# A change to a kernel

A Trainium2 kernel in Tile. Each change is traced through the code before it is run; then its result is given, and at the end why.

## The inputs

From the reference program:

~~~python
D_MODEL = 1024
BATCH = 1
SEQ = 512
DEPTH = 2
GRID_W = 64
ROPE_THETA = 10000.0
Q_BLOCK = 128
NORM_EPS = 1e-6
BRANCH = D_MODEL // 2
D_MIX = 4 * BRANCH
SSM_HEAD = 64
SSM_HEADS = BRANCH // SSM_HEAD
SSM_GROUPS = 2
SSM_STATE = 128
SSM_CHUNK = 128
D_CONV = 5
SSM_CONV_CH = BRANCH + 2 * SSM_GROUPS * SSM_STATE
RWKV_HEAD = 64
RWKV_HEADS = BRANCH // RWKV_HEAD
RWKV_RANK = 64
RWKV_SHIFT_CH = 3 * BRANCH + 2 * RWKV_RANK
RWKV_GN_EPS = 64e-5
DIFF_HEADS = 4
DIFF_HEAD = BRANCH // (2 * DIFF_HEADS)
GQA_HEAD = 128
GQA_Q_HEADS = BRANCH // GQA_HEAD
GQA_KV_HEADS = 2
PROJ_SIZES = (
    BRANCH, SSM_CONV_CH, 2 * SSM_HEADS,
    RWKV_SHIFT_CH, BRANCH,
    BRANCH, BRANCH, BRANCH, BRANCH,
    BRANCH, GQA_KV_HEADS * GQA_HEAD, GQA_KV_HEADS * GQA_HEAD, BRANCH,
)
D_IN_PROJ = sum(PROJ_SIZES)
kernel_name = "hymba_style_bidir_ssd_rwkv7_diffattn_axialgqa"
_first_inputs = setup_inputs
_narrow_inputs = setup_inputs
~~~

The reference program's inputs, by name, type and shape:

~~~text
x: float32 [1, 512, 1024]
pre_norm_w: float32 [2, 1024]
post_norm_w: float32 [2, 1024]
w_in: float32 [2, 1024, 7312]
w_out: float32 [2, 2048, 1024]
conv_w: float32 [2, 5, 1024]
conv_b: float32 [2, 1024]
ssm_a_log: float32 [2, 2, 8]
ssm_dt_bias: float32 [2, 2, 8]
ssm_d: float32 [2, 8]
ssm_norm_w: float32 [2, 512]
rwkv_mu: float32 [2, 2, 1664]
rwkv_w0: float32 [2, 2, 512]
rwkv_w2: float32 [2, 2, 64, 512]
rwkv_a0: float32 [2, 512]
rwkv_a2: float32 [2, 64, 512]
rwkv_k_k: float32 [2, 512]
rwkv_k_a: float32 [2, 512]
rwkv_r_k: float32 [2, 8, 64]
rwkv_ln_w: float32 [2, 512]
rwkv_ln_b: float32 [2, 512]
diff_lambda: float32 [2, 4, 64]
diff_norm_w: float32 [2, 128]
gqa_q_norm_w: float32 [2, 128]
gqa_k_norm_w: float32 [2, 128]
~~~

## The kernel

This version passes the check below. Parts that the changes do not touch are left out, as marked.

~~~python
import math
from contextlib import ExitStack
import numpy as np
import concourse.bass as bass
import concourse.tile as tile
from concourse import mybir
from concourse._compat import with_exitstack
F32 = mybir.dt.float32
F32R = mybir.dt.float32r
AF = mybir.ActivationFunctionType
ALU = mybir.AluOpType
AX = mybir.AxisListType.X
PSUM = bass.MemoryType.PSUM
DRAM = bass.MemoryType.DRAM
DEPTH = 2
L = 512
D = 1024
EPS = 1e-6
GN_EPS = 64e-5
CDEC = math.exp(-0.5)
LN2 = math.log(2.0)
F_P0 = 0.92
F_SV = 2.0
F_MG = 2.5
F_CH = 3.5
F_GN = 19.48
# ... lines 27 to 31 left out
RATIO = 0.93
C_LAG = 5
F_B0 = 10.3
N_RS = 5
N_LAG = 1
END = 0.98
C_ID = 0
C_RMASK = 128
C_RST64 = 256
C_ONE = C_RST64 + 128
C_ZERO = C_ONE + 1
C_GNEPS = C_ONE + 3
C_RNB = C_ONE + 4
C_KN = C_ONE + 5
C_NHALF = C_ONE + 7
C_NOM = C_NHALF + 16
C_TH = C_NOM + 64
C_I64 = C_TH + 7
C_N = C_I64 + 64
C_MNEG = C_N
C_RST128 = C_N + 256
C_ROT = C_N + 768
C_CEN = C_ROT + 576
C_MEAN = C_CEN + 128
C_E = C_MEAN + 128
C_ALL = C_E + 32
V_MUF, V_MUB, V_W0, V_A0, V_KK, V_KA, V_RK, V_LNW, V_LNB, V_CW, V_CB = 0, 13, 26, 34, 38, 42, 46, 50, 54, 58, 98
V_N = 106
R_SSM, R_D, R_DN, R_LAM, R_PRE, R_POST = 0, 512, 520, 904, 1160, 2184
@with_exitstack
def trunk(ctx: ExitStack, tc: tile.TileContext, x_in, win, wwd, wdt, wout, w2a, cols, rows, sscal, consts, out, dbg=None,
          depth=DEPTH):
    nc = tc.nc
    V, G, S, PE, SY = nc.vector, nc.gpsimd, nc.scalar, nc.tensor, nc.sync
    def mm(o, lhsT, rhs, start, stop, skip=False):
        PE.matmul(o, lhsT, rhs, start=start, stop=stop, skip_group_check=skip)
    ctx0 = ExitStack()
    cpool = ctx.enter_context(tc.tile_pool(name="const", bufs=1))
    lpool = ctx.enter_context(tc.tile_pool(name="layer", bufs=1))
    hpool = ctx.enter_context(tc.tile_pool(name="hT", bufs=1))
    wpool = ctx.enter_context(tc.tile_pool(name="w", bufs=2))
    dpool = ctx.enter_context(tc.tile_pool(name="dram", bufs=1, space=DRAM))
    warm = lpool.tile([128, 2], F32, name="warm")
    V.memset(warm[:, 0:1], 0.0)
    S.activation(warm[:, 1:2], warm[:, 0:1], AF.Exp)
    npool = ctx0.enter_context(tc.tile_pool(name="np", bufs=2))
    xts = []
    def load_x(tt):
        xts.append(npool.tile([128, D], F32, tag="xt", name="xt", bufs=4))
        SY.dma_start(out=xts[tt], in_=x_in[tt * 128:tt * 128 + 128, :])
    load_x(0)
    cst = cpool.tile([128, C_N], F32, name="cst")
# ... lines 84 to 92 left out
    cr = cpool.tile([128, 288], F32R, name="cr")
    cen2, mean2, selE = cr[:, 0:128], cr[:, 128:256], cr[:, 256:272]
    x_dram = dpool.tile([L, D], F32, name="x_dram")
    y_dram = [dpool.tile([128, L], F32, name=f"y_dram{n}") for n in range(12)]
    def tap(name, ap, dst=None):
        if dbg is not None and name in dbg:
            SY.dma_start(out=dbg[name] if dst is None else dst(dbg[name]), in_=ap)
    def rstd(pool, ss, n, inv, eps, mul=None, tag="rstd"):
        v = pool.tile([128, n], F32, tag=tag + "v", name=tag + "v")
        V.tensor_scalar(v, ss, inv, eps, op0=ALU.mult, op1=ALU.add)
        r = pool.tile([128, n], F32, tag=tag + "r", name=tag + "r")
        G.tensor_tensor(r, v, nhalf[:, 0:n], op=ALU.pow)
        if mul is not None:
            r2 = pool.tile([128, n], F32, tag=tag + "m", name=tag + "m")
            V.tensor_scalar(r2, r, mul, None, op0=ALU.mult)
            return r2
        return r
    def load_w(src, n=512):
        wf = wpool.tile([128, n], F32, tag="wf", name="wf", bufs=3)
        SY.dma_start(out=wf, in_=src)
        return wf
    def split_w(src, pool=wpool, n=""):
        wf = load_w(src)
        hi = pool.tile([128, 512], F32R, tag="whi" + n, name="whi", bufs=1 if n else 4)
        lo = pool.tile([128, 512], F32R, tag="wlo" + n, name="wlo", bufs=1 if n else 4)
        S.activation(hi, wf, AF.Copy)
        G.tensor_tensor(lo, wf, hi.bitcast(F32), op=ALU.subtract)
        return hi, lo
    hT = {}
    def pre_norm(xt, tt, lay, pool, pspool, tag):
        sq = pool.tile([128, D], F32, tag="sq", name="sq", bufs=1)
        ss = pool.tile([128, 1], F32, tag="ss", name="ss")
        S.activation(sq, xt, AF.Square, accum_out=ss)
        r = rstd(pool, ss, 1, 1.0 / D, EPS, tag="pn")
        h = pool.tile([128, D], F32, tag="h", name="h")
        V.scalar_tensor_tensor(h, xt, r[:, 0:1], lay["pre"], op0=ALU.mult, op1=ALU.mult)
        for q in range(2):
            ps = pspool.tile([128, 4, 128], F32, tag=tag, name="trp")
# ... lines 131 to 135 left out
    def load_layer(i):
        lay = {}
        c = lpool.tile([128, V_N], F32, tag="cols", name="cols")
        SY.dma_start(out=c, in_=cols[i])
        ssc = lpool.tile([64, 2], F32, tag="ssc", name="ssc")
        SY.dma_start(out=ssc, in_=sscal[i])
        lay["cols"], lay["ssc"] = c, ssc
        dv = lpool.tile([128, 46], F32, tag="dv", name="dv")
# ... lines 144 to 149 left out
    def load_row(i, off, n, pool, tag):
        t = pool.tile([128, n], F32, tag=tag, name=tag, bufs=1)
        SY.dma_start(out=t, in_=rows[i:i + 1, off:off + n].to_broadcast([128, n]))
        return t
    def proj_cm(i, g, ps, consume):
        banks = [ps.tile([128, L], F32, tag="pj", name="pjc") for _ in range(2)]
        for kq in range(4):
# ... lines 157 to 166 left out
            yield 2.6 if kq == 3 else -2.6
    def low_rank(pw, ws, tt):
        if tt % 2 == 0:
            return
        tk = slice(tt * 128 - 128, tt * 128 + 128)
        for k in range(8):
            hi, lo = ws[k // 4]
            sl = slice((k % 4) * 128, (k % 4) * 128 + 128)
            mm(pw[:, tk], hi[:, sl], hT["hi"][:, k, tk], k == 0 and tt == 1, False, True)
            mm(pw[:, tk], hi[:, sl], hT["lo"][:, k, tk], False, False, True)
            mm(pw[:, tk], lo[:, sl], hT["hi"][:, k, tk], False, k == 7 and tt == 3, True)
    def proj_early(i, g, ps, consume):
        ws = [split_w(win[i, g, :, kq * 512:(kq + 1) * 512]) for kq in range(4)]
        for tt in range(4):
            tk = slice(tt * 128, tt * 128 + 128)
            if tt % 2 == 0:
                bank = ps.tile([128, 2, 256], F32, tag="pj", name="pje")
# ... lines 184 to 193 left out
    def proj_tm(i, g, ps, consume):
        banks = [ps.tile([128, 2, 256], F32, tag="pj", name="pjt") for _ in range(2)]
        for kq in range(4):
            hi, lo = split_w(win[i, g, :, kq * 512:(kq + 1) * 512])
            for b in range(2):
                for t in range(2):
                    tk = slice((2 * b + t) * 128, (2 * b + t) * 128 + 128)
                    for k in range(2):
                        kk = kq * 2 + k
                        sl = slice(k * 256, k * 256 + 256)
                        o = banks[b][:, t, :]
                        mm(o, hT["hi"][:, kk, tk], hi[:, sl], kk == 0 and t == 0, False, True)
                        mm(o, hT["lo"][:, kk, tk], hi[:, sl], False, False, True)
                        mm(o, hT["hi"][:, kk, tk], lo[:, sl], False, kk == 7 and t == 1, True)
                if kq == 3:
                    consume(b, banks[b])
            yield 2.6 if kq == 3 else -2.6
    def rwkv(i, lay, pw, ps, rp, fill):
        c, dv = lay["cols"], lay["dv"]
        def lerp(raw, n, d, dst):
            t = rp.tile([128, L], F32, tag="tmp", name="lt", bufs=3)
            S.activation(t, raw[:, 1:513], AF.Identity, scale=dv[:, 13 * d + n:13 * d + n + 1])
            mu = c[:, V_MUF + 13 * d + n:V_MUF + 13 * d + n + 1]
            if d == 0:
                V.scalar_tensor_tensor(dst, raw[:, 0:512], mu, t, op0=ALU.mult, op1=ALU.add)
            else:
                V.scalar_tensor_tensor(dst[:, ::-1], raw[:, 2:514], mu, t, op0=ALU.mult, op1=ALU.add)
        def raw_tile(psum):
            raw = rp.tile([128, 514], F32, tag="raw", name="raw", bufs=3)
            G.memset(raw[:, 0:1], 0.0)
            G.memset(raw[:, 513:514], 0.0)
            S.activation(raw[:, 1:513], psum, AF.Copy)
            return raw
        raw = raw_tile(pw)
        low = [rp.tile([128, L], F32, tag=f"low{d}", name=f"low{d}") for d in range(2)]
# ... lines 229 to 232 left out
        def block_mm(o, m, src):
            hi = rp.tile([128, L], F32R, tag="bh", name="bh")
            lo = rp.tile([128, L], F32R, tag="bl", name="bl")
            S.activation(hi, src, AF.Copy)
            G.tensor_tensor(lo, src, hi.bitcast(F32), op=ALU.subtract)
            mm(o, m, hi, True, False)
            mm(o, m, lo, False, True)
        AR = rp.tile([128, 3, 2, 8, 64], F32, tag="AR", name="AR")
        raws = {}
        def project_rk(j):
            raws[j] = rw = {}
            def take(cc, bank):
                rw["rk"[cc]] = raw_tile(bank)
            yield from proj_cm(i, 2 * j, ps, take)
        def project_vg(j):
            rw = raws[j]
            def take(cc, bank):
                if cc == 0:
                    rw["v"] = raw_tile(bank)
                else:
                    g2 = rp.tile([128, L], F32, tag="gate", name="gate", bufs=2)
                    S.activation(g2, bank, AF.Tanh, scale=0.5)
                    V.scalar_tensor_tensor(g2, g2, 1.0, bank, op0=ALU.add, op1=ALU.mult)
                    rw["g"] = g2
            yield from proj_cm(i, 2 * j + 1, ps, take)
        sts = {}
        def prep(j):
# ... lines 260 to 262 left out
            w2 = rp.tile([128, 256], F32, tag="w2", name="w2")
            SY.dma_start(out=w2, in_=w2a[i, j])
            s["a"], s["r"] = Aa, Ar = AR[:, 0], AR[:, 1 + j % 2]
            s["lamC"] = lamC = rp.tile([128, 2, 8], F32, tag="lamC", name="lamC", bufs=2)
            s["bon"] = bon = rp.tile([128, L], F32, tag="bon", name="bon", bufs=2)
            def col(base):
                return c[:, base + j:base + j + 1]
            def dcol(base):
                return dv[:, base + j:base + j + 1]
            tm = lambda nm, tag="tmp", bufs=3: rp.tile([128, L], F32, tag=tag, name=nm, bufs=bufs)
            v3 = lambda t: t.rearrange("p (c t) -> p c t", c=8)
            for d in range(2):
# ... lines 275 to 278 left out
                p1 = ps.tile([128, L], F32, tag="g", name="p1")
                mm(p1, w2[0:64, d * 128:d * 128 + 128], low[d][0:64, :], True, True)
                yield
                p3 = ps.tile([128, L], F32, tag="g", name="p3")
# ... lines 283 to 295 left out
                p2 = ps.tile([128, L], F32, tag="g", name="p2")
# ... lines 297 to 300 left out
                lam = rp.tile([128, 8, 65], F32, tag="lam", name="lam")
                G.memset(lam[:, :, 0:1], 1.0)
                S.activation(lam[:, :, 1:65], v3(cs), AF.Exp, scale=-0.5 * CDEC)
                il = rp.tile([128, 8, 64], F32, tag="il", name="il")
# ... lines 305 to 314 left out
                BK = rp.tile([128, 2, 8, 64], F32, tag="BK", name="BK", bufs=2)
# ... lines 316 to 327 left out
                if d == 0:
                    fill.finish()
                v = tm("lv", "lv", 2)
                lerp(rw["v"], 8 + j, d, v)
                s["v"].append(v)
                if d == 1 and j < 3:
                    fill.push(project_rk(j + 1))
                rk = tm("rk")
                V.scalar_tensor_tensor(rk, r, col(V_RK), kp, op0=ALU.mult, op1=ALU.mult)
                p4 = ps.tile([128, L], F32, tag="g", name="p4")
# ... lines 338 to 346 left out
        AT = [rp.tile([128, 2, 2, 4, 2, 64], F32, tag=f"AT{n}", name=f"AT{n}") for n in range(2)]
        VT = rp.tile([128, 2, 2, 4, 64], F32, tag="VT", name="VT")
        half = [slice(0, 64), slice(64, 128)]
        each = [(cp, e, p) for cp in range(4) for e in range(2) for p in range(2)]
        every = [(d, cp, e, p) for d in range(2) for cp, e, p in each]
        ba, br = AT[0][:, :, :, :, 0, :], AT[0][:, :, :, :, 1, :]
        ka, kr = AT[1][:, :, :, :, 0, :], AT[1][:, :, :, :, 1, :]
        def banks(tags, shape, nm):
            return [ps.tile(shape, F32, tag=t, name=nm) for t in tags]
        G2, C2 = ("g", "g"), ("ch0", "ch1")
# ... lines 357 to 359 left out
        tokens = lambda nm, tag: rp.tile([128, 2, 2, 4, 64], F32, tag=tag, name=nm, bufs=1)
        flat = lambda t: t.rearrange("p d c t -> p (d c) t")
        def products(j, m, tags=G2):
            ar = AR[:, 0:2 + j % 2:1 + j % 2]
            for d in range(2):
                BK = sts[j]["BK"][d]
                pa = banks(tags, [128, 4, 128], "pa")
                for cp, e, p in each:
                    mm(pa[e][half[p], cp, :].rearrange("p (a t) -> p a t", a=2), BK[half[e], m, 2 * cp + p, :],
                       ar[half[e], :, d, 2 * cp + p, :], True, True)
                for e in range(2):
                    V.tensor_tensor(AT[m][:, e, d].rearrange("p c a t -> p c (a t)"), pa[e],
                                    rmask.unsqueeze(1).to_broadcast([128, 4, 128]), op=ALU.mult)
                yield
        def turned(src, nm):
            pt = ps.tile([128, 4, 128], F32, tag="g", name=nm)
            for cp in range(4):
                PE.transpose(pt[:, cp, :], src[:, cp * 128:cp * 128 + 128], ident)
            return pt.rearrange("p c (e k) -> p e c k", e=2)
        chans = lambda t: t.rearrange("p c t -> p (c t)")
        def by_tokens(j):
            s = sts[j]
            yield from products(j, 1)
            s["KT"], s["A"] = tokens("KT", "kt"), tokens("A", "ta")
            for d in range(2):
                S.activation(VT[:, :, d], turned(s["v"][d], "pv5"), AF.Copy)
                S.activation(s["KT"][:, :, d], turned(chans(s["BK"][d][:, 1]), "pk5"), AF.Copy)
                yield
                S.activation(s["A"][:, :, d], turned(chans(s["a"][:, d]), "pa5"), AF.Copy)
                yield
        def norm(j, ys):
            col = lambda base: c[:, base + j:base + j + 1]
            pc = ps.tile([128, L], F32, tag="g", name="pc")
            block_mm(pc, cen2, ys)
            yield
            sqc = rp.tile([128, L], F32, tag="tmp", name="sqc", bufs=3)
            S.activation(sqc, pc, AF.Square)
            pv = ps.tile([128, L], F32, tag="g", name="pv")
            block_mm(pv, mean2, sqc)
            yield
            rs = rp.tile([128, L], F32, tag="tmp", name="rs", bufs=3)
# ... lines 401 to 407 left out
            SY.dma_start(out=y_dram[j], in_=rs)
            tap("yb", rs, lambda a: a[:, j * 128:j * 128 + 128].rearrange("t c -> c t"))
            yield
        class Ahead:
            def __init__(self):
                self.gens = []
            def __call__(self, n=1):
                for _ in range(n):
                    while self.gens and next(self.gens[0], self) is self:
                        self.gens.pop(0)
            def finish(self):
                while self.gens:
                    self()
# ... lines 421 to 427 left out
        fill.credit = 0.0
        fill.scale = END * 299.5 / (4 * (15 * F_SV + 9 * F_MG + 7 * F_CH) + F_GN)
# ... lines 430 to 432 left out
        for j in range(4):
# ... lines 434 to 441 left out
            def step(n, us):
                ahead(n)
                fill(us)
            sv = rp.tile([128, 1536], F32, tag="sv", name="sv", bufs=1)
# ... lines 446 to 448 left out
            DT, DN = tokens("DT", "dt"), tokens("DN", "dn")
# ... lines 450 to 459 left out
            for jj in range(15):
                step(1, F_SV)
                n = 15 - jj
                ot = rp.tile([128, 64], F32, tag="ot", name="ot", bufs=1)
# ... lines 464 to 473 left out
            Mp = tokens("Mp", "sv")
            pm = banks(G2, [128, 8, 64], "pm")
            for d, cp, e, p in every:
                mm(pm[e][half[p], 4 * d + cp, :], ba[half[p], e, d, cp, :], DN[half[p], e, d, cp, :], True, True)
            S.activation(flat(Mp[:, 0]), pm[0], AF.Copy)
            V.tensor_copy(flat(Mp[:, 1]), pm[1])
# ... lines 480 to 482 left out
            for n in range(3):
                ph = banks(C2, [128, 8, 64], "ph")
                for e in range(2):
                    for d in range(2):
                        for cp in range(4):
                            for p in range(2):
                                mm(ph[e][half[p], 4 * d + cp, :], Mp[half[p], e, d, cp, :],
                                   (DN if n else DT)[half[p], e, d, cp, :], True, True)
                    V.tensor_tensor(flat(DN[:, e]), ph[e], flat(DT[:, e]), op=ALU.add)
                step(1, F_MG)
            TT, KT, A = DN, s["KT"], s["A"]
            X0 = tokens("X0", "sv")
            px = banks(G2, [128, 8, 64], "px")
            for d, cp, e, p in every:
                mm(px[e][half[p], 4 * d + cp, :], ka[half[p], e, d, cp, :], VT[half[p], e, d, cp, :], True, True)
            S.activation(flat(X0[:, 0]), px[0], AF.Copy)
            V.tensor_copy(flat(X0[:, 1]), px[1])
            step(1, F_MG)
            U0 = tokens("U0", "dt")
            pu = banks(C2, [128, 8, 64], "pu")
            for d, cp, e, p in every:
                mm(pu[e][half[p], 4 * d + cp, :], TT[half[p], e, d, cp, :], X0[half[p], e, d, cp, :], True, True)
            S.activation(flat(U0[:, 0]), pu[0], AF.Copy)
            V.tensor_copy(flat(U0[:, 1]), pu[1])
            pw = banks(G2, [128, 8, 64], "pw")
            for d, cp, e, p in every:
                mm(pw[e][half[p], 4 * d + cp, :], TT[half[p], e, d, cp, :], A[half[p], e, d, cp, :], True, True)
            step(1, F_MG)
            Q = rp.tile([128, 2, 8, 64], F32, tag="sv", name="Q", bufs=1)
            pq = banks(C2, [128, 8, 64], "pq")
            for n, (d, cp, e, p) in enumerate(every):
                mm(pq[p][half[e], 4 * d + cp, :], KT[half[p], e, d, cp, :], VT[half[p], e, d, cp, :], n < 4, False, True)
            for d, cp, e, p in every:
                mm(pq[p][half[e], 4 * d + cp, :], ba[half[p], e, d, cp, :], U0[half[p], e, d, cp, :], False, True, True)
            for p in range(2):
                V.tensor_tensor(Q[:, :, p::2], pq[p].rearrange("p (d c) v -> p d c v", d=2),
                                lamC[:, :, p::2].unsqueeze(3).to_broadcast([128, 2, 4, 64]), op=ALU.mult)
            W = tokens("W", "kt")
            S.activation(flat(W[:, 0]), pw[0], AF.Copy)
            V.tensor_copy(flat(W[:, 1]), pw[1])
            step(1, F_MG)
            P = rp.tile([128, 2, 8, 64], F32, tag="dn", name="P", bufs=1)
            R = rp.tile([128, 2, 8, 64], F32, tag="ta", name="R", bufs=1)
            for d in range(2):
                pp = banks(C2 if d else G2, [128, 4, 128], "pp")
                for cp, e, p in each:
                    mm(pp[p][half[e], cp, :].rearrange("p (a t) -> p a t", a=2), W[half[p], e, d, cp, :],
                       AT[0][half[p], e, d, cp, :, :], True, True)
                for p in range(2):
                    V.tensor_tensor(P[:, d, p::2, :], pp[p][:, :, 0:64], id64.unsqueeze(1).to_broadcast([128, 4, 64]),
# ... lines 533 to 535 left out
            Y0 = rp.tile([128, 2, 4, 64], F32, tag="kt", name="Y0", bufs=1)
            for d in range(2):
                py = banks(C2 if d else G2, [128, 4, 64], "py")
                for n, (lhs, rhs, (cp, e, p)) in enumerate((l, r, x) for l, r in ((VT, kr), (U0, br)) for x in each):
                    mm(py[p ^ d][half[e], 3 - cp if d else cp, :], lhs[half[p], e, d, cp, :],
                       rhs[half[p], e, d, cp, ::1 - 2 * d], n < 4, False, True)
                for b in range(2):
                    if d:
# ... lines 544 to 546 left out
            yb = ps.tile([128, L], F32, tag="yb", name="yb")
            nought(yb, True)
            St = [Q[:, d, 0, :] for d in range(2)]
            for cc in range(1, 8):
# ... lines 551 to 555 left out
                for d in range(2):
                    if cc < 7:
                        bk = ps.tile([128, 8, 64], F32, tag=f"ch{d}", name=f"bk{d}")
                        for e in range(2):
                            mm(bk[half[e], 0, :], P[half[e], d, cc, :], St[d][half[e]], True, True)
                        Sn[d] = rp.tile([128, 64], F32, tag=f"S{d}", name=f"S{d}", bufs=2)
                        V.scalar_tensor_tensor(Sn[d], bk[:, 0, :], lamC[:, d, cc:cc + 1], Q[:, d, cc, :],
                                               op0=ALU.mult, op1=ALU.add)
                    for e in range(2):
                        mm(yb[half[e], rev(d, cc)], St[d][half[e]], R[half[e], d, cc, ::1 - 2 * d], False, True, True)
                St = Sn
                step(2, F_CH)
            ahead.finish()
            ys = rp.tile([128, L], F32, tag="tmp", name="ys", bufs=3)
            for b in range(2):
                sl = lambda t: t.rearrange("p (c b t) -> p c b t", c=4, b=2)[:, :, b, :]
                V.tensor_tensor(sl(ys), sl(yb), Y0[:, b], op=ALU.add)
        for _ in norm(3, ys):
            fill(F_GN / 4)
        fill.scale = 1.0
    def ssd(i, lay, ps, sp, op, yA, fill, more):
        c, ssc = lay["cols"], lay["ssc"]
        rws = load_row(i, R_SSM, 520, sp, "srow")
        rst = sp.tile([64, L], F32, tag="of", name="rst", bufs=2)
        SY.dma_start(out=rst, in_=consts[0:64, C_RST128:C_RST128 + 512])
        mneg = sp.tile([128, 256], F32, tag="mneg", name="mneg")
# ... lines 582 to 584 left out
        for h, tag in enumerate(("whi", "wlo")):
            w = wpool.tile([128, 512], F32R, tag=tag, name=tag, bufs=4).rearrange("p (k a n) -> p k a n", k=4, a=2)
            S.activation(w[:, :, 0, :], wf[:, h], AF.Copy)
            G.tensor_tensor(w[:, :, 1, :], wf[:, h], w.bitcast(F32)[:, :, 0, :], op=ALU.subtract)
            ws.append(w.rearrange("p k a n -> p k (a n)"))
        fill.settle()
        pd = ps.tile([128, L], F32, tag="pj", name="pjd")
        for k in range(8):
            mm(pd, ws[k // 4][:, k % 4, :], hT["hi"][:, k, :], k == 0, False)
            mm(pd, ws[k // 4][:, k % 4, :], hT["lo"][:, k, :], False, k == 7)
        st = lambda nm, tag: sp.tile([64, L], F32, tag=tag, name=nm, bufs=1 if tag == "y" else 2)
# ... lines 596 to 605 left out
        an = sp.tile([64, 1], F32, tag="an", name="an")
# ... lines 607 to 613 left out
        acs = sp.tile([128, L], F32R, tag="acs", name="acs")
# ... lines 615 to 626 left out
        colT = sp.tile([128, 3, 4, 64], F32, tag="colT", name="colT")
        for n, src in enumerate((ac, dt, dec)):
            pcx = ps.tile([128, 4, 64], F32, tag="g", name="pcx")
# ... lines 630 to 632 left out
        exT = sp.tile([128, 4, 64], F32, tag="exT", name="exT")
        S.activation(exT, colT[:, 0], AF.Exp)
        gr = [{}, {}]
        def project(g):
            gr[g]["cv"] = cv = {}
            def conv(ct, bank):
                raw = sp.tile([128, 516], F32, tag="craw", name="craw", bufs=2)
# ... lines 640 to 642 left out
                acc = sp.tile([128, L], F32, tag="cacc", name="cacc", bufs=2)
# ... lines 644 to 647 left out
                cvt = sp.tile([128, L], F32, tag=f"cv{len(cv)}", name="cv", bufs=1 + (ct >= 6))
# ... lines 649 to 653 left out
            gr[g]["zs"] = zs = op.tile([128, 4, 256], F32, tag="zs", name="zs", bufs=2)
            def take_z(b, bank):
                z = zs[:, 2 * b:2 * b + 2, :]
                S.activation(z, bank, AF.Tanh, scale=0.5)
                V.scalar_tensor_tensor(z, z, 1.0, bank, op0=ALU.add, op1=ALU.mult)
            yield from proj_tm(i, 10 + 3 * g, ps, take_z)
            gr[g]["xs"] = xs = sp.tile([128, 4, 256], F32, tag="xs", name="xs", bufs=2)
            gr[g]["bt"] = bt = sp.tile([128, 4, 128], F32, tag="bt", name="bt", bufs=2)
            for n, ct in enumerate((2 * g, 2 * g + 1, 4 + g)):
                pxt = ps.tile([128, 4, 128], F32, tag="g", name="pxt")
# ... lines 664 to 667 left out
            gr[g]["gT"] = gT = sp.tile([128, 4, 128], F32, tag="gT", name="gT", bufs=2)
            pg = ps.tile([128, 4, 128], F32, tag="g", name="pg")
# ... lines 670 to 677 left out
        for g in range(2):
# ... lines 679 to 682 left out
            etot = sp.tile([128, 2, 4, 4], F32, tag="etot", name="etot")
            y = sp.tile([128, 4, 256], F32, tag="y", name="y")
            yd = None
            for h in range(4):
                ex = []
                for d in range(2):
                    ri = d * 8 + 4 * g + h
                    pr = ps.tile([128, L], F32, tag="g", name="prow")
# ... lines 691 to 693 left out
                    ar = sp.tile([128, 4, 128], F32, tag="ar", name="ar", bufs=2)
# ... lines 695 to 707 left out
                mt = sp.tile([128, 4, 128], F32, tag="mt", name="mt", bufs=2)
                V.tensor_tensor(mt, ex[1], gT, op=ALU.mult)
                fill(F_S2)
                if h % 2 == 0:
                    yd = ps.tile([128, 4, 2, 64], F32, tag="g", name="yd")
# ... lines 713 to 716 left out
            H = [[None] * 4, [None] * 4]
            for step in range(3):
                stp = ps.tile([128, 2, 256], F32, tag="g", name="stp")
                for d in range(2):
# ... lines 721 to 723 left out
                    xd = sp.tile([128, 4, 64], F32, tag="xd", name="xd", bufs=2)
# ... lines 725 to 727 left out
                    hn = sp.tile([128, 256], F32, tag=f"H{d}{step}", name="H")
                    if step == 0:
                        V.tensor_copy(hn, stp[:, d, :])
                    else:
                        G.tensor_tensor(hn.rearrange("p (h v) -> p h v", h=4),
                                        H[d][ch].rearrange("p (h v) -> p h v", h=4),
                                        etot[:, d, ch, :].unsqueeze(2).to_broadcast([128, 4, 64]), op=ALU.mult)
                        V.tensor_tensor(hn, hn, stp[:, d, :], op=ALU.add)
                    H[d][nx] = hn
                fill(F_S3)
            for ch in range(4):
                po = ps.tile([128, 2, 256], F32, tag="g", name="po")
                ds = [d for d in range(2) if H[d][ch] is not None]
                for d in ds:
                    mm(po[:, d, :], cv[6 + g][:, ch * 128:ch * 128 + 128], H[d][ch], True, True)
                of = sp.tile([128, 2, 256], F32, tag="of", name="of", bufs=2)
                for d in ds:
                    row = 32 * d + 4 * g
                    V.tensor_tensor(of[:, d, :].rearrange("p (h v) -> p h v", h=4),
                                    po[:, d, :].rearrange("p (h v) -> p h v", h=4),
                                    exT[:, ch, row:row + 4].unsqueeze(2).to_broadcast([128, 4, 64]), op=ALU.mult)
                    G.tensor_tensor(y[:, ch, :], y[:, ch, :], of[:, d, :], op=ALU.add)
                fill(F_S4)
                sk = sp.tile([128, 256], F32, tag="sk", name="sk", bufs=2)
                G.tensor_tensor(sk.rearrange("p (h v) -> p h v", h=4), xs[:, ch, :].rearrange("p (h v) -> p h v", h=4),
                                rws[:, R_D + 4 * g:R_D + 4 * g + 4].unsqueeze(2).to_broadcast([128, 4, 64]), op=ALU.mult)
                V.scalar_tensor_tensor(y[:, ch, :], sk, 0.5, y[:, ch, :], op0=ALU.mult, op1=ALU.add)
            tap("ssdy", y, lambda a: a[:, g * 256:g * 256 + 256].rearrange("(c p) v -> p c v", p=128))
            V.scalar_tensor_tensor(y, y, 0.5, zs, op0=ALU.mult, op1=ALU.mult)
            ss = sp.tile([128, 4], F32, tag="ss", name="ss")
            for ch in range(4):
                jk = sp.tile([128, 256], F32, tag="sk", name="jk", bufs=2)
                S.activation(jk, y[:, ch, :], AF.Square, accum_out=ss[:, ch:ch + 1])
            r = rstd(sp, ss, 4, 1.0 / 256, EPS)
            fill(F_S5)
            yA[g] = zs
            for ch in range(4):
                V.scalar_tensor_tensor(yA[g][:, ch, :], y[:, ch, :], r[:, ch:ch + 1],
                                       rws[:, R_SSM + g * 256:R_SSM + g * 256 + 256], op0=ALU.mult, op1=ALU.mult)
            tap("ya", yA[g], lambda a: a[:, g * 256:g * 256 + 256].rearrange("(c p) v -> p c v", p=128))
    def softmax_rows(sc, ap):
        nm = ap.tile([128, 1], F32, tag="nm", name="nm", bufs=4)
        V.tensor_reduce(nm, sc, axis=AX, op=ALU.max, negate=True)
        p = ap.tile([128, L], F32, tag="p", name="p", bufs=2)
        sm = ap.tile([128, 1], F32, tag="sm", name="sm", bufs=4)
        S.activation(p, sc, AF.Exp, bias=nm, accum_out=sm)
        r = ap.tile([128, 1], F32, tag="rs", name="rs", bufs=6)
        V.reciprocal(r, sm)
        return p, r, sm
    def gate(i, g, ys, ps, ap):
        def take(b, bank):
            th = ap.tile([128, 2, 256], F32, tag="rt", name="gth", bufs=2)
            S.activation(th, bank, AF.Tanh, scale=0.5)
            V.scalar_tensor_tensor(th, th, 1.0, bank, op0=ALU.add, op1=ALU.mult)
            for n in range(2):
                y = ys[n][:, 2 * b:2 * b + 2, :]
                G.tensor_tensor(y, y, th[:, :, n * 128:n * 128 + 128], op=ALU.mult)
        yield from proj_tm(i, g, ps, take)
    def pT_av(p, va, qb, ps, ap):
        pt = ps.tile([128, 4, 128], F32, tag="g", name="ptp")
        for kt in range(4):
            PE.transpose(pt[:, kt, :], p[:, kt * 128:kt * 128 + 128], ident)
        ptS = ap.tile([128, 4, 128], F32, tag="ptS", name="ptS", bufs=1)
        S.activation(ptS, pt, AF.Copy)
        ob = ps.tile([128, 128], F32, tag="g", name="ob")
        for kt in range(4):
            mm(ob, ptS[:, kt, :], va[:, kt, :], kt == 0, kt == 3)
        return ob
    def to_chan(qr, n, scale, ps, ap, parts=False):
        pt = ps.tile([128, 4, 128], F32, tag="g", name="pqt")
        for tt in range(4):
            PE.transpose(pt[:, tt, :], qr[:, tt, n * 128:n * 128 + 128], ident)
        if parts:
            pt = pt.rearrange("p a b -> p (a b)")
            hi, lo = [ap.tile([128, L], F32R, tag=f"qT{n + m}", name=f"qT{n + m}") for m in (0, 2)]
            S.activation(hi, pt, AF.Copy, scale=scale)
            V.scalar_tensor_tensor(lo, pt, scale, hi.bitcast(F32), op0=ALU.mult, op1=ALU.subtract)
            return hi, lo
        t = ap.tile([128, L], F32, tag=f"qT{n}", name=f"qT{n}")
        S.activation(t.rearrange("p (a b) -> p a b", a=4), pt, AF.Copy, scale=scale)
        return t
    def rotate(x, cos, sin, shape, ap):
        m = x.shape[1]
        view = lambda a: a.rearrange("p (a b) t -> p a b t", a=shape[0]) if len(shape) == 2 else a
        ts = []
        for h in range(2):
            t = ap.tile([128, 16, 32], F32, tag="rt", name="rt", bufs=2)
            G.tensor_tensor(view(t[:, 0:m, :]), view(x[:, :, 1 - h, :]), sin, op=ALU.mult)
            ts.append(t[:, 0:m, :])
        for h in range(2):
            V.tensor_tensor(view(x[:, :, h, :]), view(x[:, :, h, :]), cos, op=ALU.mult)
        V.tensor_tensor(x[:, :, 0, :], x[:, :, 0, :], ts[0], op=ALU.subtract)
        V.tensor_tensor(x[:, :, 1, :], x[:, :, 1, :], ts[1], op=ALU.add)
    def attention(i, rws, rot, ps, ap):
        li = 0.8 - 0.6 * math.exp(-0.3 * i)
        lr = load_row(i, R_LAM, 256, ap, "v0").rearrange("p (a b) -> p a b", a=4)
        lt = ap.tile([128, 2, 64], F32, tag="rt", name="lt", bufs=2)
        V.tensor_tensor(lt, lr[:, 0::2, :], lr[:, 1::2, :], op=ALU.mult)
        le = ap.tile([128, 2], F32, tag="le", name="le")
        V.tensor_reduce(le, lt, axis=AX, op=ALU.add)
        S.activation(le, le, AF.Exp)
        nlam = ap.tile([128, 1], F32, tag="nlam", name="nlam")
# ... lines 830 to 833 left out
        def head(n):
            ys[n] = ap.tile([128, 4, 128], F32, tag="y", name="y", bufs=3)
            return ys[n]
        def value(u):
            vs[u] = ap.tile([128, 4, 128], F32, tag=f"v{u % 2}", name=f"v{u % 2}")
            return vs[u]
        def diff_v(u):
            v = [value(u), value(u + 1)]
            def take(b, bank):
                for n in range(2):
                    S.activation(v[n][:, 2 * b:2 * b + 2, :], bank[:, :, n * 128:n * 128 + 128], AF.Copy)
            yield from proj_tm(i, 15 + 2 * u, ps, take)
        def diff_qk(u):
            qs[u] = qk = ap.tile([128, 4, 256], F32, tag="qk", name="qk")
            yield from (proj_tm if u else proj_early)(i, 14 + 2 * u, ps,
                               lambda b, bank: S.activation(qk[:, 2 * b:2 * b + 2, :], bank, AF.Copy))
            rotate(qk.rearrange("p t (m h f) -> p (t m) h f", h=2, f=32), cos, sin, (4, 4), ap)
            yield 0.0
        def gqa_qkv(u):
            g = u - 4
            qs[u] = qk = ap.tile([128, 4, 384], F32, tag="qk", name="gqk")
            vv = value(u)
            ss = ap.tile([128, 4, 3], F32, tag="gss", name="gss")
            def take(b, bank, h0, n):
                for t in range(2):
                    for h in range(n):
                        jk = ap.tile([128, 128], F32, tag="rt", name="jk", bufs=2)
                        S.activation(jk, bank[:, t, h * 128:h * 128 + 128], AF.Square,
                                     accum_out=ss[:, 2 * b + t, h0 + h:h0 + h + 1])
                S.activation(qk[:, 2 * b:2 * b + 2, h0 * 128:(h0 + n) * 128], bank[:, :, 0:n * 128], AF.Copy)
            def take_kv(b, bank):
                take(b, bank, 2, 1)
                S.activation(vv[:, 2 * b:2 * b + 2, :], bank[:, :, 128:256], AF.Copy)
# ... lines 867 to 882 left out
        def chan(u):
            if u < 4:
                qT[u] = [to_chan(qs[u], n, 0.125 if n == 0 else 1.0, ps, ap, True) for n in range(2)]
                yield 0.9
            else:
                qT[u] = [to_chan(qs[u], n, 1.0 if n == 2 else 128.0 ** -0.5, ps, ap) for n in range(3)]
                yield 1.3
        def diff_attend(u):
            y = head(u)
            for qb in range(4):
                pr = []
                for cc in range(2):
                    hp = slice(64 * cc, 64 * cc + 64)
                    sc = ps.tile([128, L], F32, tag="g", name="sc")
# ... lines 897 to 902 left out
                r1 = ap.tile([128, 1], F32, tag="r1", name="r1", bufs=4)
# ... lines 904 to 908 left out
            sq = ap.tile([128, 4, 128], F32, tag="rt", name="osq", bufs=2)
            S.activation(sq, y, AF.Square)
            ss = ap.tile([128, 4], F32, tag="oss", name="oss")
# ... lines 912 to 916 left out
        def gqa_attend(u):
            for h in range(2):
                y = head(2 * u - 4 + h)
                for qb in range(4):
                    sc = ps.tile([128, L], F32, tag="g", name="sc")
                    mm(sc, qT[u][h][:, qb * 128:qb * 128 + 128], qT[u][2], True, True)
                    p, r, _ = softmax_rows(sc, ap)
                    yield 0.9
                    V.tensor_scalar(r, r, 0.5, None, op0=ALU.mult)
                    ob = pT_av(p, vs[u], qb, ps, ap)
                    S.activation(y[:, qb, :], ob, AF.Copy, scale=r[:, 0:1])
                    yield 1.3
        def gated(g, n):
            yield from gate(i, g, [ys[n], ys[n + 1]], ps, ap)
            for m in (n, n + 1):
                SY.dma_start(out=y_dram[4 + m], in_=ys[m].rearrange("p a b -> p (a b)"))
                tap("yc" if m < 4 else "yd", ys[m],
                    lambda a: a[:, (m % 4) * 128:(m % 4) * 128 + 128].rearrange("(c p) v -> p c v", p=128))
# ... lines 935 to 966 left out
        def __init__(self, *gens):
            self.gens, self.credit, self.whole, self.scale = list(gens), 0.0, True, 1.0
        def step(self):
            try:
                cost = next(self.gens[0])
                self.credit -= abs(cost)
                self.whole = cost >= 0
            except StopIteration:
                self.gens.pop(0)
                self.whole = True
        def __call__(self, us):
            self.credit += us * self.scale
            while self.gens and self.credit > 0:
                self.step()
        def push(self, gen):
            self.settle()
            self.gens.insert(0, gen)
            self.mark = len(self.gens)
        def settle(self):
            while not self.whole:
                self.step()
        def finish(self):
            while len(self.gens) >= self.mark:
                self.step()
        def drain(self):
            while self.gens:
                self.step()
    class Bank:
        def __init__(self, pool, bufs, names={}, other=None):
            self.pool, self.bufs, self.names, self.other = pool, bufs, names, other
        def tile(self, shape, dt, tag, name):
            tag = self.names.get(tag, tag)
            if tag not in self.bufs:
                return self.other.tile(shape, dt, tag, name)
            return self.pool.tile(shape, dt, tag=tag, name=name, bufs=self.bufs[tag])
# ... lines 1002 to 1004 left out
    cf = npool.tile([128, 288], F32, name="cf", bufs=1)
    SY.dma_start(out=cf, in_=consts[:, C_CEN:C_ALL])
    lay = load_layer(0)
    lay["pre"] = pre0
    psc = ctx.enter_context(tc.tile_pool(name="ps", bufs=1, space=PSUM, reuse_waits="tile"))
    ps = Bank(psc, {"pj": 2, "g": 2, "ga": 1})
    pa = Bank(psc, ps.bufs, {"g": "ga"})
    hT["hi"] = hpool.tile([128, 8, L], F32R, tag="hhi", name="hhi")
    hT["lo"] = hpool.tile([128, 8, L], F32R, tag="hlo", name="hlo")
    ws = [split_w(wwd[0, :, n * 512:n * 512 + 512], npool, str(n)) for n in range(2)]
    pw = ps.tile([128, L], F32, tag="pj", name="pjw")
    for tt in range(4):
        pre_norm(xts[tt], tt, lay, npool, ps, "g")
        low_rank(pw, ws, tt)
    V.tensor_copy(cr, cf)
    ctx0.close()
    for i in range(depth):
        right = ExitStack()
        pool_r = lambda name: right.enter_context(tc.tile_pool(name=name, bufs=1, side="right", reuse_waits="tile"))
        ap = pool_r("at")
        rws = load_row(i, R_DN, 384, ap, "arow")
        rot = ap.tile([128, 576], F32, tag="rot", name="rot")
        SY.dma_start(out=rot, in_=consts[:, C_ROT:C_ROT + 576])
        left = ExitStack()
        fill = Filler(attention(i, rws, rot, pa, ap))
        with tc.tile_pool(name="psr", bufs=1, space=PSUM, reuse_waits="tile") as psr, \
                tc.tile_pool(name="rw", bufs=1, reuse_waits="tile") as rp:
            rwkv(i, lay, pw, Bank(psc, ps.bufs, {}, Bank(psr, {"ch0": 1, "ch1": 1, "yb": 1})), rp, fill)
# ... lines 1033 to 1035 left out
        psm = left.enter_context(tc.tile_pool(name="psm", bufs=1, space=PSUM, reuse_waits="tile"))
        op = left.enter_context(tc.tile_pool(name="op", bufs=1, reuse_waits="tile"))
        pm = Bank(psm, {"mix": 3})
        yA = [None, None]
        yhl = {}
        rp2 = {}
        def turn():
            right.close()
            rp2["p"] = pool_r("yh")
            yield 0.0
        def split_y(kt, pool):
            if kt >= 4:
                pool = rp2["p"]
                y = pool.tile([128, L], F32, tag="y", name="y", bufs=2)
# ... lines 1050 to 1052 left out
            else:
                src = ps.tile([128, L], F32, "pj", "ytr")
# ... lines 1055 to 1058 left out
            hi = pool.tile([128, L], F32R, tag=f"whi{kt}" if kt < 2 else f"yhi{kt}", name="yhi", bufs=1)
            lo = pool.tile([128, L], F32R, tag=f"wlo{kt}" if kt < 2 else f"ylo{kt}", name="ylo", bufs=1)
# ... lines 1061 to 1063 left out
        def split_wout(kt, hf, pool=wpool, n=""):
            wf = load_w(wout[i, kt * 128:kt * 128 + 128, hf * 512:hf * 512 + 512])
            hi = pool.tile([128, 512], F32R, tag="whi" + n, name="whi", bufs=1 if n else 4)
            lo = pool.tile([128, 512], F32R, tag="wlo" + n, name="wlo", bufs=1 if n else 4)
            S.activation(hi, wf, AF.Copy)
            (V if kt % 2 else G).tensor_tensor(lo, wf, hi.bitcast(F32), op=ALU.subtract)
            return hi, lo
        def add_to(o, kt, tt, w, start, stop):
            tk = slice(tt * 128, tt * 128 + 128)
            mm(o, yhl[kt][0][:, tk], w[0], start, False)
            mm(o, yhl[kt][1][:, tk], w[0], False, False)
            mm(o, yhl[kt][0][:, tk], w[1], False, stop)
        mix = [[], []]
        def accumulate(hf, kts, pool, start=False, stop=False):
            for kt in kts:
                if kt not in yhl:
                    split_y(kt, pool)
                w = split_wout(kt, hf)
                if not mix[hf]:
                    mix[hf] = [pm.tile([128, L], F32, "mix", "mix") if n else ps.tile([128, L], F32, "ga", "mix")
                               for n in range(4)]
                for tt in range(4):
                    add_to(mix[hf][tt], kt, tt, w, start and kt == kts[0], stop and kt == kts[-1])
                yield 2.7
        with tc.tile_pool(name="sd", bufs=1, reuse_waits="tile") as sp:
# ... lines 1089 to 1091 left out
        with tc.tile_pool(name="fin", bufs=2, reuse_waits="tile") as fp:
# ... lines 1093 to 1097 left out
            m0 = fp.tile([128, 4, L], F32, tag="m0", name="m0", bufs=1)
            ss = fp.tile([128, 4, 2], F32, tag="mss", name="mss", bufs=1)
            def square(tt, hf):
                jk = fp.tile([128, L], F32, tag="jk", name="jk", bufs=1)
                S.activation(jk, mix[hf][tt], AF.Square, accum_out=ss[:, tt, hf:hf + 1])
# ... lines 1103 to 1108 left out
            if not last:
                hT["hi"] = hpool.tile([128, 8, L], F32R, tag="hhi", name="hhi")
                hT["lo"] = hpool.tile([128, 8, L], F32R, tag="hlo", name="hlo")
                pw = ps.tile([128, L], F32, tag="pj", name="pjw")
            ws = [split_wout(kt, 1, fp, str(kt)) for kt in rest]
            wl = []
            def finish(tt):
                square(tt, 1)
                xt = fp.tile([128, D], F32, tag="xt", name="xt")
                SY.dma_start(out=xt, in_=x_src[tt * 128:tt * 128 + 128, :])
                s1 = fp.tile([128, 1], F32, tag="ms1", name="ms1")
                V.tensor_tensor(s1, ss[:, tt, 0:1], ss[:, tt, 1:2], op=ALU.add)
                r = rstd(fp, s1, 1, 1.0 / D, EPS, tag="po")
                t1 = fp.tile([128, D], F32, tag="t1", name="t1")
# ... lines 1123 to 1167 left out
    def tables(ps):
        a = (ps[:, None] * inv[None, :]).astype(np.float32)
        co, si = np.cos(a), np.sin(a)
        return co, si
    lay = lambda t: t.reshape(4, 128, -1).transpose(1, 0, 2).reshape(128, -1)
# ... lines 1173 to 1223 left out
    w2 = np.zeros((n, 4, 128, 256), np.float32)
# ... lines 1225 to 1244 left out
def kernel(**inputs):
    import concourse.bacc as _bacc
    from concourse.bass_utils import run_bass_kernel_spmd as _run
    arrays = _arrays(inputs)
    nc = _bacc.Bacc("TRN2", target_bir_lowering=False, num_devices=1)
    args = [nc.dram_tensor(f"in_{k}_dram", v.shape, F32, kind="ExternalInput").ap() for k, v in arrays.items()]
    args.append(nc.dram_tensor("out_0_dram", (L, D), F32, kind="ExternalOutput").ap())
    with tile.TileContext(nc) as tc:
        trunk(tc, *args)
    r = _run(nc, [{f"in_{k}_dram": v for k, v in arrays.items()}], core_ids=[0])
    return r.results[0]["out_0_dram"].reshape(1, L, D)
~~~

## The check

Each version is built for the chip and then run in the instruction-level simulator with its race detector on. The run must end, and the outputs must be finite and agree with the reference within bounds. A version can fail by a data race, a semaphore race, a deadlock, NaN or inf, wrong values, a read of memory that it has not written, or a refusal by the build. The simulator fills memory that was never written with NaN and refuses most reads of bytes that still belong to an earlier tile. Tile gives a tile its slot at its first write; tiles of one tag take their slots in the order in which the code first writes them, while other ready work may be reordered; a deadlock over slots is found when the kernel is built. The race detector takes semaphore waits and drains, with what follows from them, as order. Queue order serves between TensorE's matmuls and transposes, except in the row-tile case below; on another engine it does not order a compute instruction's write after an earlier compute instruction's read, whatever the distance. It also counts as data races, when nothing orders them, two engines on one PSUM bank and 32-partition quadrant, reads included; two matmuls from different row tiles of one tiling mode into one bank and quadrant; and two Pool instructions in which different Q7 cores both read or both write the same 16 partitions, the cores being counted from each operand's start partition. A wait on an engine's compute instruction covers its earlier compute instructions. Most reads of SBUF or PSUM bytes last written under another tensor's name are refused, padding included.

## Change 1, to the kernel above

~~~diff
--- before.py
+++ after.py
@@ -353,7 +353,7 @@
         ka, kr = AT[1][:, :, :, :, 0, :], AT[1][:, :, :, :, 1, :]
         def banks(tags, shape, nm):
             return [ps.tile(shape, F32, tag=t, name=nm) for t in tags]
-        G2, C2 = ("g", "g"), ("ch0", "ch1")
+        G2, C2 = ("g", "g"), ("ch", "g")
         zeros = cr[:, 272:273].to_broadcast([128, 128])
         nought = lambda o, start: mm(o, zeros, hT["hi"][:, 0, 0:o.shape[-1]], start, True, not start)
         rev = lambda d, cc: slice((7 * d + (1 - 2 * d) * cc) * 64, (7 * d + (1 - 2 * d) * cc) * 64 + 64)
@@ -555,7 +555,7 @@
                 Sn = [None, None]
                 for d in range(2):
                     if cc < 7:
-                        bk = ps.tile([128, 8, 64], F32, tag=f"ch{d}", name=f"bk{d}")
+                        bk = ps.tile([128, 8, 64], F32, tag="g" if d else "ch", name=f"bk{d}")
                         for e in range(2):
                             mm(bk[half[e], 0, :], P[half[e], d, cc, :], St[d][half[e]], True, True)
                         Sn[d] = rp.tile([128, 64], F32, tag=f"S{d}", name=f"S{d}", bufs=2)
@@ -784,12 +784,12 @@
                 G.tensor_tensor(y, y, th[:, :, n * 128:n * 128 + 128], op=ALU.mult)
         yield from proj_tm(i, g, ps, take)
     def pT_av(p, va, qb, ps, ap):
-        pt = ps.tile([128, 4, 128], F32, tag="g", name="ptp")
+        pt = ps.tile([128, 4, 128], F32, tag="h", name="ptp")
         for kt in range(4):
             PE.transpose(pt[:, kt, :], p[:, kt * 128:kt * 128 + 128], ident)
         ptS = ap.tile([128, 4, 128], F32, tag="ptS", name="ptS", bufs=1)
         S.activation(ptS, pt, AF.Copy)
-        ob = ps.tile([128, 128], F32, tag="g", name="ob")
+        ob = ps.tile([128, 128], F32, tag="h", name="ob")
         for kt in range(4):
             mm(ob, ptS[:, kt, :], va[:, kt, :], kt == 0, kt == 3)
         return ob
@@ -1008,7 +1008,7 @@
     lay["pre"] = pre0
     psc = ctx.enter_context(tc.tile_pool(name="ps", bufs=1, space=PSUM, reuse_waits="tile"))
     ps = Bank(psc, {"pj": 2, "g": 2, "ga": 1})
-    pa = Bank(psc, ps.bufs, {"g": "ga"})
+    pa = Bank(psc, ps.bufs, {"g": "ga", "h": "ga"})
     hT["hi"] = hpool.tile([128, 8, L], F32R, tag="hhi", name="hhi")
     hT["lo"] = hpool.tile([128, 8, L], F32R, tag="hlo", name="hlo")
     ws = [split_w(wwd[0, :, n * 512:n * 512 + 512], npool, str(n)) for n in range(2)]
@@ -1029,7 +1029,9 @@
         fill = Filler(attention(i, rws, rot, pa, ap))
         with tc.tile_pool(name="psr", bufs=1, space=PSUM, reuse_waits="tile") as psr, \
                 tc.tile_pool(name="rw", bufs=1, reuse_waits="tile") as rp:
-            rwkv(i, lay, pw, Bank(psc, ps.bufs, {}, Bank(psr, {"ch0": 1, "ch1": 1, "yb": 1})), rp, fill)
+            pa.names["h"], pa.other = "gb", Bank(psr, {"gb": 1})
+            rwkv(i, lay, pw, Bank(psc, ps.bufs, {}, Bank(psr, {"ch": 1, "yb": 1})), rp, fill)
+            pa.names["h"] = "ga"
         last = i == depth - 1
         x_src = x_in if i == 0 else x_dram
         x_dst = out if last else x_dram
~~~

### Trace

1. The hunks in order.
   - `C2` goes from `("ch0", "ch1")` to `("ch", "g")`, so every `banks(C2, ...)` takes its second bank from tag "g". The users are ph, pu, pq, and pp and py at d = 1.
   - In the scan, `bk` moves from `ch{d}` to "ch" for d = 0 and "g" for d = 1.
   - In `pT_av`, `ptp` and `ob` move from tag "g" to tag "h".
   - `pa` maps "h" to "ga" by default.
   - Around `rwkv`, "h" maps to "gb" and `pa.other` is a Bank over psr with `{"gb": 1}`. The rwkv Bank over psr becomes `{"ch": 1, "yb": 1}`, and "h" returns to "ga" after the call.

2. Bank count. psc has "pj" 2, "g" 2 and "ga" 1, which is 5 banks. psr had ch0, ch1 and yb; it now has ch, yb and gb, again 3. The total is 8 of the 8 banks that the Trainium skill's PSUM page gives per partition. Later psm opens `{"mix": 3}` after psr closes, which is 5 + 3 = 8. Every tile here is at most 512 fp32 wide, so each is one bank. Space is settled.

3. Does the "h" lookup resolve? `tag = self.names.get(tag, tag)` gives "gb" during rwkv. "gb" is not in `ps.bufs`, so `self.other.tile(...)` is called, and that Bank has "gb" in its bufs and allocates from psr. Afterwards "h" gives "ga", which is in bufs. `pa` has its own names dict, so the assignment does not touch the shared default `{}`. The printed callers of `pT_av` get `pa`.

4. Can an `ob` outlive psr? In `gqa_attend`, `ob = pT_av(...)` is followed directly by `S.activation(y[:, qb, :], ob, ...)`, with no yield between, so no gb tile is pending when the generator is suspended. In `diff_attend` the corresponding lines are left out, so nothing is claimed for it. Inside `pT_av`, ptp is read into ptS before ob is written, so a single gb slot turns over there.

5. Now the "g" tag, which has 2 slots. Its users in the main line of one j include pm (2), ph[1] for three n, px (2), pu[1], pw (2), pq[1], pp and py, plus whatever `ahead` issues. The question for each is whether its release depends on a later "g" tile.
   - pm: read by `S.activation(flat(Mp[:, 0]), pm[0], ...)` and `V.tensor_copy(flat(Mp[:, 1]), pm[1])` at once. Released before ph.
   - ph, n = 0, 1, 2: ph[0] in ch, ph[1] in g. Each is read by the `V.tensor_tensor(flat(DN[:, e]), ph[e], ...)` after its eight-pair group, before `step(1, F_MG)`. At n = 1 ph[1] reads DN[1], written at n = 0, so that write is complete first. No later g tile is needed.
   - px: read into X0, whose slot "sv" comes from Mp; Mp's last reader is ph at n = 2. Released.
   - pu: pu[0] ch, pu[1] g. Read into U0, tag "dt", freed by the last ph add that reads DT. Released.

6. pw is different. `pw = banks(G2, [128, 8, 64], "pw")` takes both g slots. Its matmuls follow, then `step(1, F_MG)`, then pq, and only after pq come the reads:
   - `W = tokens("W", "kt")`
   - `S.activation(flat(W[:, 0]), pw[0], AF.Copy)`
   - `V.tensor_copy(flat(W[:, 1]), pw[1])`

   Those are the only readers of pw, so both g slots stay held until W is written.

7. When may W be written? `tokens` has `bufs=1`, and W uses tag "kt", the tag of `s["KT"] = tokens("KT", "kt")`. W's first write needs KT's slot, which is free only after KT's last read. KT is read by the first pq loop: `mm(pq[p][half[e], 4 * d + cp, :], KT[half[p], e, d, cp, :], VT[...], n < 4, False, True)`. For p = 0 the output is pq[0], for p = 1 it is pq[1]. Half of the 32 matmuls (2 d × 4 cp × 2 e) write pq[1], and each reads KT.

8. Where does pq[1] live? Before the change it was in ch1, which pu[1] had already left, so pq could run while pw sat on both g slots. Now `pq = banks(C2, ...)` gives pq[0] "ch" and pq[1] "g". Both g slots belong to pw[0] and pw[1], first written earlier in code. So the chain is:
   - pq[1]'s first write waits for a g slot, hence for a read of pw[0] or pw[1] to finish;
   - either read is the writer of W, and waits for slot "kt";
   - slot "kt" waits for all KT reads, among them the sixteen that write pq[1].

   This is a closed cycle.

9. Can reordering open it? Could pq[1] take its slot ahead of pw? Tiles of one tag are first written in code order, and pw[0] and pw[1] come before pq[1]. Could pw drain elsewhere? No other reader exists. Could W take another slot? `bufs=1` under "kt" excludes it. Any `ahead` tiles issued in the step between that use g would also want it after pw; before the change they could simply wait while pq ran in ch0 and ch1, so they would add delay but do not create this cycle. `reuse_waits="tile"` may alter how waits are expressed, but the three dependences are real in any form.

10. The remaining places, briefly. At pp, d = 0 takes two g banks, read into P ("dn") and R ("ta"), whose former owners TT and A are last read by pu and pw; d = 1 takes ch and g after that. The scan's bk for d = 1 is read by the `V.scalar_tensor_tensor(Sn[d], bk[:, 0, :], ...)` right after it, before `step(2, F_CH)`. py's evacuation is partly in left-out lines. None of these is needed for the finding.

11. Weighing. The cycle of pw, W/KT and pq[1] occurs in the first j of the first layer, on every schedule, and is purely a matter of slots, so it is expected to be met when the kernel is built, before any data is computed. No space refusal or name fault precedes it in the printed lines. The forecast is a deadlock over slots.

Verdict before the run: it deadlocks (chance of passing: 3 in 100).

### Result

The version deadlocked.

~~~text
DeadlockException: Deadlock detected!
Tile cols_9371 (needed by I-9372, InstDMACopy from kernel.py::139) is waiting for a slot of tag 'cols' (without tag= or offset=, a tile's tag is its name) of pool 'layer' (bufs=1); all of that tag's slots are held by cols_103.
Tile ssc_9373 (needed by I-9374, InstDMACopy from kernel.py::141) is waiting for a slot of tag 'ssc' (without tag= or offset=, a tile's tag is its name) of pool 'layer' (bufs=1); all of that tag's slots are held by ssc_105.
Tile yb_3700 (needed by I-3701, InstMatmult from kernel.py::67) is waiting for a slot of tag 'yb' (without tag= or offset=, a tile's tag is its name) of pool 'psr' (bufs=1); all of that tag's slots are held by yb_2043.
Tile lam_3727 (needed by I-3728, InstMemset from kernel.py::302) is waiting for a slot of tag 'lam' (without tag= or offset=, a tile's tag is its name) of pool 'rw' (bufs=1); all of that tag's slots are held by lam_2926.
Tile w2_4706 (needed by I-4707, InstDMACopy from kernel.py::264) is waiting for a slot of tag 'w2' (without tag= or offset=, a tile's tag is its name) of pool 'rw' (bufs=1); all of that tag's slots are held by w2_2821.
Tile W_1847 (needed by I-1848, InstActivation from kernel.py::521) is waiting for a slot of tag 'kt' of pool 'rw' (bufs=1); all of that tag's slots are held by KT_916.
Tile raw_4090 (needed by I-4091, InstMemset from kernel.py::223) is waiting for a slot of tag 'raw' (without tag= or offset=, a tile's tag is its name) of pool 'rw' (bufs=3); all of that tag's slots are held by raw_2216, raw_2226, raw_2944.
Tile pq_1780 (needed by I-1782, InstMatmult from kernel.py::67) is waiting for a slot of tag 'g' of pool 'ps' (bufs=2); all of that tag's slots are held by pw_1706, pw_1707.
Tile sv_2433 (needed by I-2436, InstMemset from kernel.py::450) is waiting for a slot of tag 'sv' (without tag= or offset=, a tile's tag is its name) of pool 'rw' (bufs=1); all of that tag's slots are held by Q_1778.
[cut]
~~~

## Trying a fix

Trace step 8 found it: pq_1780 waits for "g", held by pw_1706 and pw_1707, while W_1847 waits for "kt", held by KT_916. A repair must let pq finish before pw takes its slots; reordering needs no bank or SBUF. The message is cut.

~~~diff
--- before.py
+++ after.py
@@ -505,8 +505,4 @@
             S.activation(flat(U0[:, 0]), pu[0], AF.Copy)
             V.tensor_copy(flat(U0[:, 1]), pu[1])
-            pw = banks(G2, [128, 8, 64], "pw")
-            for d, cp, e, p in every:
-                mm(pw[e][half[p], 4 * d + cp, :], TT[half[p], e, d, cp, :], A[half[p], e, d, cp, :], True, True)
-            step(1, F_MG)
             Q = rp.tile([128, 2, 8, 64], F32, tag="sv", name="Q", bufs=1)
             pq = banks(C2, [128, 8, 64], "pq")
@@ -518,4 +514,8 @@
                 V.tensor_tensor(Q[:, :, p::2], pq[p].rearrange("p (d c) v -> p d c v", d=2),
                                 lamC[:, :, p::2].unsqueeze(3).to_broadcast([128, 2, 4, 64]), op=ALU.mult)
+            pw = banks(G2, [128, 8, 64], "pw")
+            for d, cp, e, p in every:
+                mm(pw[e][half[p], 4 * d + cp, :], TT[half[p], e, d, cp, :], A[half[p], e, d, cp, :], True, True)
+            step(1, F_MG)
             W = tokens("W", "kt")
             S.activation(flat(W[:, 0]), pw[0], AF.Copy)
~~~

With pq first, its KT reads and the Q writes need nothing from pw, so "kt" and the "g" slot come free. W can then drain pw, and the g tiles of ahead follow. TT and A still outlive pw, and no bank or buffer is added. The remaining risk is left-out code: prep tiles held across a step, the evacuation of py, or diff_attend holding a "gb" tile. No printed line shows a second cycle, so a pass is likely. Chance of passing: 82 in 100.

The patched version passed the check.

The run confirms that the slots no longer form a cycle; the patched version was not run on a chip. The patch cures the fault and keeps the whole change. It moves the pw matmuls and the `step` work that stood between the U0 copies and pq to after the Q writes. The try's "TT and A still outlive pw" is wrong: pw's matmuls are their last printed reads, and pw itself is held until W is written. The cause's "must let pq finish before pw takes its slots" is too strong: W could likely take "sv", with Q in "kt" and Y0 in "sv", and drain pw first; no run tested that.

## Why change 1 failed

The deciding rule comes from the check and the code: a slot is taken at first write, tiles of one tag are first written in code order, and each tag has a fixed number of bufs. Before the change `pq[1]` had "ch1" to itself once `pu[1]` was read, so pw could hold both "g" slots until KT's last read let W be written.

On a chip. The build stops while the instructions are being ordered, so no program exists and nothing reaches a chip.

The trace in hindsight. The forecast was right, and steps 6 to 8 decided it. In step 10, "last read by pu and pw" is false for TT if taken in order: pw's matmuls read TT too, after pu, so pw is its last reader; the finding does not depend on it. Step 10 also stated that pp is read into R, but R's write is in lines that are left out. Step 5's list of "g" users omits the scan's `bk` for d = 1, which steps 1 and 10 name. Step 9's answers on reordering and `reuse_waits` are borne out by the stopped build. Step 4 rightly left `diff_attend` open, and the patched version passed with the gb mapping unchanged.

To carry over. When a tile moves to a tag shared with other tiles, list who holds that tag's slots at its first write and what each holder's last read must write. If all the slots are held, and every holder's last read waits for a slot that is freed only after the moved tile's own writes, the slots form a cycle.
